# A change to a kernel

A Trainium2 kernel in raw Bass. Each change is traced through the code before it is run; then its result is given, and at the end why.

## The inputs

From the reference program:

~~~python
D_MODEL = 2048
BATCH = 1
SEQ = 256
DEPTH = 1
DEC_BATCH = 8
DEC_SEQ = 4
PAST_LEN = 2048
PAGE_SIZE = 128
HEAD_DIM = 128
N_HEADS_A = 8
N_HEADS_B = 8
N_KV_B = 2
HPG = N_HEADS_B // N_KV_B
D_A = N_HEADS_A * HEAD_DIM
D_B = N_HEADS_B * HEAD_DIM
D_KV_B = N_KV_B * HEAD_DIM
ROPE_DIM = HEAD_DIM // 4
ROPE_THETA = 500000.0
SB_QBLOCK = 128
CMP_LEN = 32
CMP_STRIDE = 16
SLC_BLOCK = 64
N_SELECT = 16
WINDOW = 512
NSA_QBLOCK = 32
WIN_QBLOCK = 128
FORCE_SCORE = 1.0e4
PEER_HEADS = 8
PEER_NKEYS = 128
PEER_N = PEER_NKEYS * PEER_NKEYS
PEER_QDIM = 256
PEER_TOPK = 16
PEER_TBLOCK = 128
ALPHA = (2 * DEPTH) ** 0.25
BETA = (8 * DEPTH) ** -0.25
LN_EPS = 1e-5
IN_SIZES = (D_A, D_A, D_A, D_B, D_KV_B, D_KV_B, D_KV_B, D_KV_B, D_KV_B, D_KV_B, 3 * N_HEADS_B)
VALUE_PARTS = (2, 5, 7, 9)
IN_COLS = 3 * D_A + D_B + 6 * D_KV_B + 3 * N_HEADS_B
kernel_name = "sb_nsa_peer_hybrid_step"
~~~

The reference program's inputs, by name, type and shape:

~~~text
x_prompt: float32 [1, 256, 2048]
x_sample: float32 [8, 4, 2048]
cache_a: float32 [1, 160, 128, 2, 8, 128]
cache_nsa: float32 [1, 160, 128, 4, 2, 128]
state_win: float32 [1, 8, 512, 2, 2, 128]
page_table: int32 [8, 16]
w_in: float32 [1, 2048, 5656]
cmp_pe_k: float32 [1, 32, 128]
cmp_w1_k: float32 [1, 32, 128, 128]
cmp_w2_k: float32 [1, 128, 128]
cmp_pe_v: float32 [1, 32, 128]
cmp_w1_v: float32 [1, 32, 128, 128]
cmp_w2_v: float32 [1, 128, 128]
w_out: float32 [1, 2048, 2048]
ln1_g: float32 [1, 2048]
ln1_b: float32 [1, 2048]
peer_w_query: float32 [1, 2048, 2048]
peer_sub_keys: float32 [1, 2, 128, 128]
peer_u: float32 [1, 16384, 2048]
peer_v: float32 [1, 16384, 2048]
ln2_g: float32 [1, 2048]
ln2_b: float32 [1, 2048]
~~~

## The kernel

This version passes the check below. Parts that the changes do not touch are left out, as marked.

~~~python
from contextlib import ExitStack, contextmanager
import numpy as np
import concourse.bass as bass
from concourse import mybir
F32 = mybir.dt.float32
U32 = mybir.dt.uint32
I32 = mybir.dt.int32
ALU = mybir.AluOpType
ACT = mybir.ActivationFunctionType
AX = mybir.AxisListType
P = 128
DM = 2048
KT = DM // P
NPROMPT = 256
NB, NT = 8, 4
NSMP = NB * NT
T = NPROMPT + NSMP
PAST, PAGE, NPAGE = 2048, 128, 16
HD = 128
NH = 8
NG, HPG = 2, 4
ROPE = 32
SEL_BLOCK, NSEL, NTOP = 64, 33, 16
WIN = 512
NCP = (NPROMPT - 32) // 16 + 1
NCS = (PAST + NT - 32) // 16 + 1
PTOK, PNEW = NPROMPT, NSMP
NGRP = T // NSMP
GROUPS_1 = 5
ROWS_1 = NSMP * (GROUPS_1 - 4)
TOK_1 = P + ROWS_1
ROWS_2 = T - TOK_1
ROWS_P = NPROMPT - TOK_1
# ... lines 34 to 39 left out
SCALE = 1.0 / float(np.sqrt(HD))
ALPHA = 2.0 ** 0.25
EPS = 1e-5
NEG = -1.0e30
# ... lines 44 to 46 left out
QA, KA, VA, QB, KC, VC, KS, VS, KW, VW = 0, 8, 16, 24, 32, 34, 36, 38, 40, 42
NM = 44
ORDER = ([QA + h for h in range(NH)] + [KC, KC + 1, VC, VC + 1] + [KA + h for h in range(NH)] + [VA + h for h in range(NH)]
         + [QB + h for h in range(NH)] + [KS, KS + 1, KW, KW + 1, VS, VS + 1, VW, VW + 1])
ROPED = [[KC, KC + 1], [QB + h for h in range(4)], [QB + h for h in range(4, NH)], [KS, KS + 1, KW, KW + 1]]
# ... lines 52 to 58 stand in the diff
_at = 0
for _name, _n in CONST_COLS.items():
    CONST_AT[_name] = _at
    _at += _n
NCONST = _at
def constants():
    c = np.zeros((P, NCONST), np.float32)
    def put(name, a):
        c[:a.shape[0], CONST_AT[name]:CONST_AT[name] + a.shape[1]] = a
# ... lines 68 to 86 left out
    rows = np.zeros((NSMP, 2, P))
# ... lines 88 to 93 left out
    put("win_add", np.where(np.arange(4)[None, :] <= row_t[:, None], NEG, 0.0))
    q = np.arange(2)[None, :, None] * P + p[:, None, None]
# ... lines 96 to 101 stand in the diff
    put("group", ((p[:, None] // 16 == p[None, :] // 16) & (p[:, None] % NT == p[None, :] % NT)).astype(np.float32))
    s = np.arange(NSEL)
# ... lines 104 to 118 left out
RING = 8
# ... lines 120 to 123 left out
SWAP_AT = {STEP[ms[-1]] + 2: n for n, ms in enumerate(ROPED)}
# ... lines 125 to 130 stand in the diff
TAPS = {taps_tick(kv, i) + piece: (kv, i, piece) for kv in range(2) for i in range(2 * NB) for piece in range(2)}
def item_ticks(after):
# ... lines 133 to 181 left out
    def __init__(self, slots):
        self.slot, self.full, self.used, self.room = {}, {}, {}, {}
        self.n, self.last, self.in_slot = 0, [-1] * slots, [0] * slots
# ... lines 185 to 192 left out
    def __init__(self):
        super().__init__(RING)
        order = []
        for step, m in enumerate(ORDER):
            order.append((("w_in", m), 1))
            for name, at in (("ak", AK_AT), ("av", AV_AT)):
                if step in at:
                    order += [((name, at[step], b4), 2) for b4 in range(4)]
        order += [(("av", i, b4), 2) for i in range(8, 16) for b4 in range(4)]
        order += [(("wo", k), 1) for k in range(16)]
        for key, dmas in order:
            self.add(key, self.n % RING, dmas)
        for k in range(16):
            self.add(("wq", k), k % 4, 1)
class Background(Items):
    def __init__(self):
        super().__init__(4)
        for i in range(4 * NB):
            self.add(("cmp", i // 16, i % 16), 2 + i % 2, 8)
        self.last[0] = self.last[1] = self.n - 1
        k = 0
        for h in range(2):
            for name, count, dmas in (("ks", 8, 8), ("kw", 2, 1), ("vs", 8, 8), ("vw", 2, 1)):
                for i in range(count):
                    self.add((name, h, i), k % 4, dmas)
                    k += 1
        self.attended = self.n
        for name in ("wo", "wq"):
            for i in range(16):
                self.add((name, i), k % 4, 1)
                k += 1
class Chain:
    def __init__(self, eng, sem):
        self.eng, self.sem, self.n, self.loop = eng, sem, 0, None
# ... lines 227 to 231 left out
    def do(self, ins):
        ins.then_inc(self.sem, 1)
        self.n += 1
        self.eng.wait_ge(self.sem, self.value())
    def tell(self, ins, sem, value):
        ins.then_inc(sem, 1)
        self.eng.wait_ge(sem, value)
# ... lines 239 to 247 left out
AT_CONST = 0
AT_SMALL = 2880
AT_H = AT_SMALL + 1344
AT_PROJ = AT_H + 3 * DM
AT_X = AT_PROJ + NM * T
AT_RING = AT_X + KT * T
AT_T = AT_RING + RING * 2048
# ... lines 255 to 257 left out
def hybrid_step(nc, dram, outs):
    stream, later_items = Stream(), Background()
    with ExitStack() as ctx:
        def sem(name):
            return ctx.enter_context(nc.semaphore(name))
        sb = ctx.enter_context(nc.sbuf_tensor("sb", [P, WORDS], F32))
        bank = [ctx.enter_context(nc.psum_tensor(f"bank{i}", [P, 512], F32)) for i in range(8)]
        def words(at, *shape):
            n = int(np.prod(shape))
            v = sb[:, at:at + n]
            if len(shape) == 1:
                return v
            names = " ".join("abcd"[:len(shape)])
            return v.rearrange(f"p ({names}) -> p {names}", **{"abcd"[i]: s for i, s in enumerate(shape)})
        const = {k: words(AT_CONST + a, CONST_COLS[k]) for k, a in CONST_AT.items()}
        ident, ones = const["ident"], const["ones"]
        _small = [AT_SMALL]
        def small(*shape):
            at = _small[0]
            _small[0] += int(np.prod(shape))
            assert _small[0] <= AT_H
# ... lines 279 to 288 stand in the diff
        soft = small(64)
# ... lines 290 to 292 left out
        ln = small(64)
        sub_keys = small(2, P)
        proj = words(AT_PROJ, NM, T)
        x_t = words(AT_X, KT, T)
# ... lines 297 to 303 stand in the diff
        x_pc, e_pc = words(AT_H, 256), words(AT_H + 256, 256)
# ... lines 305 to 321 left out
        dve_step, act_step = sem("dve_step"), sem("act_step")
# ... lines 323 to 344 left out
        v_b = words(AT_H + 2048, 2, 4, P)
        s_pr = [words(at, 2, 2, 2 * P) for at in (AT_H + 3072, AT_T + 6400)]
        p_pr_t = [words(at, 2, 2, 2, P) for at in (AT_H + 4096, AT_T + 7424)]
        p_prc_t = [words(AT_H + 5120 + 256 * k, 2, P) for k in range(2)]
        s_prc = [words(AT_H + 5632 + 32 * k, 2, 16) for k in range(2)]
        pr_max = [words(AT_H + 5696 + 6 * k, 6) for k in range(2)]
        pr_sum = [words(AT_H + 5708 + 6 * k, 6) for k in range(2)]
# ... lines 352 to 355 left out
        SPARSE_BANKS = (bank[2], bank[3]), (bank[6], bank[7])
        STICK_BANKS = (bank[4], bank[5]), (bank[6], bank[7]), (bank[2], bank[3]), (bank[6], bank[7])
        cmp_bank, out_bank = bank[4], bank[5]
        vp_turned, vp_in = sem("vp_turned"), sem("vp_in")
        pb_scored, pb_neg, pb_negc, pb_exp, pb_p, pb_turned, pb_turned_in, pb_cmp_in, pb_pv, pb_out = (sem(n) for n in (
            "pb_scored", "pb_neg", "pb_negc", "pb_exp", "pb_p", "pb_turned", "pb_turned_in", "pb_cmp_in", "pb_pv", "pb_out"))
# ... lines 362 to 368 stand in the diff
        o_a = words(AT_T, 2, 2, 512)
# ... lines 370 to 374 left out
        SPREAD_2 = {246 + k: (8 + k,) for k in range(8)}
# ... lines 376 to 389 stand in the diff
            at = _tail[0]
# ... lines 391 to 416 left out
        vcmp = words(AT_H + 4096, NB, NG * P)
# ... lines 418 to 438 left out
        tok_in, norm_in, sub_in = sem("tok_in"), sem("norm_in"), sem("sub_in")
        wo_evac, ln_mu, ln_sq, ln_var, ln_sd, h_in, h_turned, h_t_in = (sem(n) for n in (
            "wo_evac", "ln_mu", "ln_sq", "ln_var", "ln_sd", "h_in", "h_turned", "h_t_in"))
# ... lines 442 to 450 left out
        v_fresh_in, v_again, saved = sem("v_fresh_in"), sem("v_again"), sem("saved")
# ... lines 452 to 485 left out
        def _(sp):
# ... lines 487 to 528 left out
            def later_pages(key, first, table, chosen=range(8)):
                found = [page(sp, first + j) for j in chosen]
                rows, full = later_room(key)
                for j, pg in zip(chosen, found):
                    sp.dma_start(rows[:, 256 * j:256 * j + 256], table(pg).rearrange("a p n -> (a p) n")).then_inc(full, 16)
            def later_block(key, src):
# ... lines 535 to 540 stand in the diff
                                range(8) if kv == 0 and i < 2 else range(0, 8, 2))
                    if kv and i == 0:
                        sp.wait_ge(later_used, 16)
                        sp.dma_start(w1_one, dram["cmp_w1"][:, 1].rearrange("p (a l) e -> p a l e", a=2)).then_inc(w1_one_in, 16)
# ... lines 545 to 572 left out
        def _(act):
# ... lines 574 to 626 left out
            def values_out():
                for n in range(6):
# ... lines 629 to 636 stand in the diff
                    act.activation(s[:, n // 2, n % 2, 0:nk], s[:, n // 2, n % 2, 0:nk], ACT.Exp, bias=pr_max[u % 2][:, n:n + 1], scale=SCALE,
                                   accum_out=pr_sum[u % 2][:, n:n + 1]).then_inc(pb_exp, 1)
# ... lines 639 to 645 stand in the diff
                                   ).then_inc(pb_turned_in, 1)
            def stick_in(k):
                for j in range(2):
# ... lines 649 to 651 left out
                    act.activation(z_pr[k % 3][:, j], STICK_BANKS[k][j][:, 0:3 * P], ACT.Copy, scale=SCALE).then_inc(pa_z_in, 1)
# ... lines 653 to 672 left out
            stick_in(3)
# ... lines 674 to 682 stand in the diff
                act.activation(o_a[:, 1, c], bank[c][:, :], ACT.Copy).then_inc(o_a_in, 1)
            def norm_square(n, tt, c, junk):
                act.wait_ge(ln_mu, c)
                act.activation(junk[0:n], h_nat[0:n, tt, :], ACT.Square, bias=ln[0:n, 8 + tt:9 + tt],
                               accum_out=ln[0:n, 12 + tt:13 + tt]).then_inc(ln_sq, 1)
# ... lines 688 to 700 left out
            def exp_of_gates(tt, p):
                b = best_s[rows_of[tt], 32 * p:32 * p + 32]
                act.wait_ge(gate_arg, 4 * tt + p + 1)
                act.activation(b, b, ACT.Exp).then_inc(gate_e, 1)
            def gelu_exp16(r):
                act.wait_ge(act_arg, r + 1)
                act.activation(e16, u16, ACT.Exp, scale=-GELU_C).then_inc(act_e, 1)
            def replicate(g, q):
                if g == GROUPS_1 + 2:
# ... lines 710 to 715 stand in the diff
            def score_in(m, tt, count):
                act.wait_ge(s_mm, count)
                own = rows_of[tt]
                act.activation(s_key[tt][own, m, :], bank[5 if (m, tt) == (2, 1) else 2 + m % 2][own, P * tt:P * tt + P], ACT.Copy).then_inc(s_in, 1)
            def first_queries(m):
                act.wait_ge(wq_first, m + 1)
                act.activation(q_t[:, m % 2, 0:P], bank[(0, 5, 1)[m]][:, 0:P], ACT.Copy).then_inc(q_in, 1)
# ... lines 723 to 818 left out
            def background(t):
# ... lines 820 to 824 left out
                if t in CMP_EXP:
# ... lines 826 to 831 stand in the diff
                    pick_sums()
# ... lines 833 to 889 left out
            for t in range(SLOTS_ALL + LAG):
# ... lines 891 to 896 left out
# ... lines 897 to 902 stand in the diff
            act.wait_ge(ln_mu, 7)
            act.activation(words(AT_T, 512), end_rows, ACT.Square, bias=ln[:, 34:35], accum_out=ln[:, 35:36]).then_inc(ln_sq, 1)
            act.wait_ge(ln_var, 7)
            act.activation(ln[:, 37:38], ln[:, 36:37], ACT.Sqrt).then_inc(ln_sd, 1)
            act.wait_ge(y_ready, 4)
            for c in range(2, 4):
                act.dma_start(outs["out_y"][NPROMPT:T, 512 * c:512 * c + 512], end_rows[32 * c:32 * c + 32, :]).then_inc(y_out, 16)
        @block.tensor
        def _(pe):
# ... lines 912 to 1001 left out
            def sample_values(i, j, cs=range(2)):
                half, pp = i // 8, i % 8
                if pp % 2 == 0 and j == 0:
                    pe.wait_ge(z_t_in, 4 * half + pp // 2 + 1)
                if pp == 0 and j == 0:
                    if half:
                        pe.wait_ge(proj_evac, 2 + NM)
                    else:
                        pe.wait_ge(new_dve, 3)
                rows = [arrived("av", i, b4) for b4 in range(4)]
                for c in cs:
                    for b4 in range(4):
                        r = slice(32 * b4, 32 * b4 + 32)
                        mm = pe.matmul(bank[(0 if half else 6) + c][r, :], z_t[:, half, 2 * pp + j, r],
                                       rows[b4][:, 1024 * j + 512 * c:1024 * j + 512 * c + 512],
                                       start=(pp == 0 and j == 0), stop=(pp == 7 and j == 1))
                        if j == 1 and c == 1:
                            mm.then_inc(item_used, 1)
# ... lines 1020 to 1083 left out
            for h in range(NH):
# ... lines 1085 to 1130 stand in the diff
                    pe.wait_ge(new_dve, 5)
# ... lines 1132 to 1176 left out
            sample_values(11, 1)
# ... lines 1178 to 1194 stand in the diff
                for c in range(2):
# ... lines 1196 to 1443 left out
            def out_of(i):
# ... lines 1445 to 1457 stand in the diff
                if c == 0:
                    pe.wait_ge(h_in, 6)
# ... lines 1460 to 1496 left out
            def background(t):
                if t in CMP_TURN:
                    taps_turn(*CMP_TURN[t])
                if t in TAPS:
# ... lines 1501 to 1506 stand in the diff
                    pick_group()
# ... lines 1508 to 1581 left out
        def _(dve):
# ... lines 1583 to 1595 left out
            def gate_of_tokens():
                dve.wait_ge(gate_act, 3)
                ch.do(dve.tensor_scalar_add(smp_gate_tok[0:NSMP], gates_e[0:NSMP, 48:72], 1.0))
# ... lines 1599 to 1604 stand in the diff
                    own = gate_tmp[:, h].rearrange("p (h b) -> p h b", b=3)
# ... lines 1606 to 1608 left out
            def pad_queries():
                dve.wait_ge(proj_evac, 2 + NH)
# ... lines 1611 to 1715 left out
            for n in range(2):
                dve.wait_ge(v_turned, n + 1)
                dve.tensor_copy(v_fresh[0:NSMP, 4 * n:4 * n + 4, :],
# ... lines 1719 to 1733 stand in the diff
                    src = SPARSE_BANKS[u % 2][i][:, :].rearrange("p (r k) -> p r k", r=2)[:, :, 0:nk]
# ... lines 1735 to 1757 stand in the diff
                sv = s.rearrange("p h b n -> p (h b) n")[:, :, 0:nk]
# ... lines 1759 to 1771 stand in the diff
                dve.wait_ge(pa_z_in, 2 * k + 2)
                ch.tell(dve.scalar_tensor_tensor(out=e_pr[k % 3], in0=z, scalar=-1.0, in1=z, op0=ALU.mult, op1=ALU.min), pa_neg, k + 1)
            def stick_soft(k):
                sp = sp_pr[k % 3]
# ... lines 1776 to 1812 left out
            stick_out(3)
# ... lines 1814 to 1826 stand in the diff
                    if h % 4 == 0:
                        dve.wait_ge(o_a_t, 2 * half + h // 4 + 1)
                    rows = proj[:, QA + h, PTOK + 16 * half:PTOK + 16 * half + 16].rearrange("p (b t) -> p b t", t=NT)
                    own = bank[4 + 2 * half + h // 4][:, P * (h % 4):P * (h % 4) + P].rearrange("p (b h t) -> p b h t", b=4, h=NH)[:, :, h]
                    dve.tensor_tensor(rows, rows, own, ALU.add).then_inc(mix_a, 1)
            dve.wait_ge(rows_out, 64)
            ch.do(dve.memset(q_pad, 0.0))
            for g in range(NG):
                dst = q_pad[:, :, g, 16 * g:16 * g + 16].rearrange("p b (h t) -> p b h t", t=NT)
                src = proj[:, QB + HPG * g:QB + HPG * g + HPG, PTOK:T].rearrange("p h (b t) -> p b h t", t=NT)
                ch.do(dve.tensor_copy(dst, src))
            for n, m in enumerate((KS, KW)):
# ... lines 1839 to 1846 stand in the diff
            dve.wait_ge(tok_in, 32)
# ... lines 1848 to 1864 left out
            def norm_var(n, tt, c):
                dve.wait_ge(ln_sq, c)
# ... lines 1867 to 1873 stand in the diff
                dve.wait_ge(ln_sd, c)
# ... lines 1875 to 1881 stand in the diff
# ... lines 1882 to 2090 left out
            def second_rows(n):
# ... lines 2092 to 2094 left out
                hh = h_nat[0:ROWS_2, 2, 512 * n:512 * n + 512]
# ... lines 2096 to 2101 stand in the diff
                    cmp_gelu(*CMP_GELU[s])
# ... lines 2103 to 2208 left out
            dve.wait_ge(saved, 1)
            for s in range(SLOTS_ALL):
# ... lines 2211 to 2213 left out
                    collect(COLLECT[s])
# ... lines 2215 to 2220 stand in the diff
            dve.wait_ge(parts_in, 4)
            dve.wait_ge(norm_copied, 18)
            dve.wait_ge(v_used, SLOTS_ALL)
            ch.tell(dve.scalar_tensor_tensor(out=end_rows, in0=end_rows, scalar=ALPHA, in1=bank[(NGRP - 1) % 2][:, :], op0=ALU.mult, op1=ALU.add,
                                             accum_out=ln[:, 33:34]), group_out, 4 * NGRP - 3)
# ... lines 2226 to 2235 left out
        def _(pool):
# ... lines 2237 to 2249 left out
            pool.dma_start(outs["out_win_v"], dram["win_v"]).then_inc(rows_out, 16)
# ... lines 2251 to 2253 left out
            pool.dma_start(outs["out_a"], proj[:, KA:QB, :]).then_inc(rows_out, 16)
            pool.dma_start(outs["out_n"], proj[:, KC:NM, :]).then_inc(rows_out, 16)
            pool.wait_ge(o_a_t, 4)
            pool.wait_ge(mix_a, 16)
            pool.dma_start(h_nat[:, 0, :], dram["tokens"][0:P]).then_inc(tok_in, 16)
# ... lines 2259 to 2265 stand in the diff
                pool.indirect_dma_start(rows[j % 4], None, dram[table], bass.IndirectOffsetOnAxis(ap=idx, axis=0)).then_inc(full[j % 4], 16)
# ... lines 2267 to 2331 left out
    dram = {k: nc.dram_tensor("in_" + k, a.shape, _mybir.dt.from_np(a.dtype), kind="ExternalInput").ap()
            for k, a in arrays.items()}
# ... lines 2334 to 2350 left out
~~~

## The check

Each version is built for the chip and then run in the instruction-level simulator with its race detector on. The run must end, and the outputs must be finite and agree with the reference within bounds. A version can fail by a data race, a semaphore race, a deadlock, NaN or inf, wrong values, a read of memory that it has not written, or a refusal by the build. The simulator fills memory that was never written with NaN and refuses most reads of bytes that still belong to an earlier tile.

## Change 1, to the kernel above

~~~diff
--- before.py
+++ after.py
@@ -52,7 +52,7 @@
 STEP = {m: step for step, m in enumerate(ORDER)}
 VTILES = list(range(VA, VA + NH)) + [VS, VS + 1, VW, VW + 1]
 CONST_COLS = {"ident": 128, "ones": 128, "new_add": 64, "win_add": 4, "cmp_slc": 33, "group": 128, "lower": NSEL * NSEL,
-              "fold": 32, "iota16": 16,
+              "fold": 32, "iota16": 16, "strip_add": 32, "strip_cmp": 60,
               "suffix": 128, "swap": 128, "strict": 128, "causal": 256, "new_sb": 32, "cmp_add": 30, "cmp_mul": 30,
               "tok_row": 256, "head_row": 8}
 CONST_AT = {}
@@ -96,6 +96,9 @@
     seen = (np.arange(NCP)[None, None, :] * 16 + 31) <= q
     put("cmp_add", np.where(seen, 0.0, NEG).reshape(P, -1))
     put("cmp_mul", seen.astype(np.float32).reshape(P, -1))
+    put("strip_add", np.where(np.arange(32)[None, :] > p[:, None] % 32, NEG, 0.0))
+    at = P + 32 * np.arange(4)[None, :, None] + p[:, None, None] % 32
+    put("strip_cmp", np.where(np.arange(NCP)[None, None, :] * 16 + 31 <= at, 0.0, NEG).reshape(P, -1))
     i, j = np.arange(NCS)[:, None], np.arange(NSEL)[None, :]
     lo, hi = np.maximum(i * 16, j * SEL_BLOCK), np.minimum(i * 16 + 32, (j + 1) * SEL_BLOCK)
     put("cmp_slc", (np.maximum(hi - lo, 0) / 16).astype(np.float32))
@@ -125,6 +128,12 @@
 LAG = 19
 SLOTS_ALL = 32 * NGRP
 TAPS_AT = 10
+FULL_UNITS, EARLY_UNITS, UNITS = 4, 6, 12
+LATE_AT, LATE_STEP = 14, 6
+LATE = {LATE_AT + LATE_STEP * n: EARLY_UNITS + n for n in range(UNITS - EARLY_UNITS)}
+def late_ticks(after):
+    return {t + after: u for t, u in LATE.items()}
+LATE_MASK, LATE_EXP, LATE_NORM, LATE_TURN, LATE_PV, LATE_OUT = (late_ticks(n) for n in (1, 2, 3, 4, 5, 6))
 def taps_tick(kv, i):
     n = 2 * NB * kv + i
     return TAPS_AT + 5 * n // 2
@@ -279,10 +288,11 @@
             return words(at, *shape)
         prompt_kcmp = small(NG, 16)
         prompt_vcmp = small(NG, P)
+        cmp_pe = small(2, 32)
+        prompt_gate = small(2, 24)
         cmp_w2 = small(2, P)
-        cmp_pe = small(2, 32)
         pe_bias = small(2)
-        prompt_gate = small(2, 24)
+        strip_gate = small(4, NG, 3)
         smp_gate_tok = small(24)
         smp_gate = small(2, 3)
         gate_tmp = small(2, 24)
@@ -297,7 +307,7 @@
         ring = [words(AT_RING + 2048 * s, 2048) for s in range(RING)]
         def mix(kt):
             return proj[:, QA + kt, :] if kt < NH else proj[:, QB + kt - NH, :]
-        smp_mix_t = x_t[:, :, PTOK:T]
+        smp_mix_t = words(AT_X + 2 * DM, KT, NSMP)
         pe_prod = words(AT_H, 8, P)
         pe_quarter = words(AT_H + 1024, 4, P)
         pe_part = words(AT_H + 1536, 2, P)
@@ -362,7 +372,43 @@
         pa_z, pa_z_in, pa_neg, pa_log, pa_sp, pa_g, pa_arg, pa_exp, pa_w, pa_pv, pa_out = (sem(n) for n in (
             "pa_z", "pa_z_in", "pa_neg", "pa_log", "pa_sp", "pa_g", "pa_arg", "pa_exp", "pa_w", "pa_pv", "pa_out"))
         def prompt_unit(u):
-            return u // 4, (u // 2) % 2, 2 * (u % 2)
+            return (u // 2) % 2, 2 * (u % 2)
+        k_late = [[words(AT_PROJ + 5376 + 256 * g, 2 * P) for g in range(NG)], [words(AT_PROJ + 5888, 2 * P), words(AT_X + 2560, 2 * P)]]
+        v_late = words(AT_PROJ + 4352, 2, 4, P)
+        kcmp_late, vcmp_late = words(AT_X + 2816, NG, 16), words(AT_X + 2848, NG, P)
+        mix_2a = words(AT_CONST + CONST_AT["suffix"], NH, ROWS_P)
+        mix_2b = words(AT_CONST + CONST_AT["suffix"] + NH * ROWS_P, NG, ROWS_P // 32, HPG, 32)
+        strip_q, strip_q_in = words(AT_H + 5720, NG, HPG, 32), sem("strip_q_in")
+        def mix_2(kt, own):
+            return mix_2a[:, kt, own:own + 32] if kt < NH else mix_2b[:, (kt - NH) // HPG, own // 32, (kt - NH) % HPG, :]
+        def strip_unit(u):
+            return (u - FULL_UNITS) % 2, (u - FULL_UNITS) // 2
+        def exps_done(u):
+            return 5 * min(u, FULL_UNITS) + 3 * max(u - FULL_UNITS, 0)
+        class Strip:
+            def __init__(self, u):
+                self.g, self.j = strip_unit(u)
+                self.nk = P + 32 * (self.j + 1)
+                g, heads = self.g, slice(QB + HPG * self.g, QB + HPG * self.g + HPG)
+                if self.j == 0:
+                    k = u % 2
+                    self.q, self.out = strip_q[:, g], proj[:, heads, P:P + 32]
+                    self.k = [proj[:, KS + g, 0:self.nk], proj[:, KW + g, 0:self.nk]]
+                    self.v, self.kcmp, self.vcmp = v_b, prompt_kcmp, prompt_vcmp
+                    self.scores = SPARSE_BANKS[k][0]
+                    self.cmp, self.cmp_t, self.pv = cmp_bank[:, 0:NCP], cmp_bank[0:NCP, 0:P], out_bank[:, 0:P]
+                    self.s, self.p_t = s_pr[k][:, 0], p_pr_t[k][:, 0]
+                    self.sc, self.p_ct = s_prc[k][:, 0, 0:NCP], p_prc_t[k][0:NCP, 0]
+                    self.max, self.sum = pr_max[k], pr_sum[k]
+                else:
+                    self.q = self.out = mix_2b[:, g, self.j - 1]
+                    self.k = [k_late[n][g][:, 0:self.nk] for n in range(2)]
+                    self.v, self.kcmp, self.vcmp = v_late, kcmp_late, vcmp_late
+                    self.scores = bank[5]
+                    self.cmp, self.cmp_t, self.pv = bank[6][:, 0:NCP], bank[6][0:NCP, P:2 * P], bank[6][:, 2 * P:3 * P]
+                    self.s, self.p_t = words(AT_X, 2, 2 * P), words(AT_X + 512, 2, 2, P)
+                    self.p_ct, self.sc = words(AT_X + 1024, P)[0:NCP], words(AT_X + 1152, NCP)
+                    self.max, self.sum = words(AT_X + 1168, 6), words(AT_X + 1174, 6)
         z_t = words(AT_T, 2, NPAGE, P)
         z_nat = words(AT_T, 2, NPAGE * P)
         sp_nat, e_nat = words(AT_T + 4096, NPAGE * P), words(AT_T + 6144, NPAGE * P)
@@ -376,14 +422,13 @@
         SPREAD = {**SPREAD_1, **SPREAD_2}
         SPREAD_END = {254: 0, 255: 1}
         h_nat = words(AT_H, 3, DM)
-        h_t = x_t
-        norm = words(AT_PROJ + 2304, 2, DM)
+        h_t = words(AT_X, KT, TOK_1)
+        norm = [words(AT_PROJ + 2304, DM), words(AT_T + 6144, DM)]
         norm_2 = words(AT_PROJ + 2048, 2, DM)
         h_t2 = words(AT_PROJ + 2048, KT, ROWS_2)
-        mix_2 = words(AT_CONST + CONST_AT["suffix"], KT, ROWS_P)
         smp_norm = words(AT_PROJ, 2, DM)
         s_key = [words(AT_PROJ, 16, P), words(AT_H + DM, 16, P), words(AT_PROJ, 16, P)]
-        x_half = [words(AT_X, KT, T)[:, :, P * k:P * k + P] for k in range(2)]
+        x_half = [words(AT_X + DM * k, KT, P) for k in range(2)]
         h_rep0, h_rep1 = words(AT_H + 4096, KT, P), words(AT_PROJ + 2048, KT, P)
         _tail = [AT_PROJ + 6144]
         def tail(*shape):
@@ -535,6 +580,7 @@
                 rows, full = later_room(key)
                 sp.dma_start(rows, src).then_inc(full, 16)
             sp.wait_ge(saved, 1)
+            sp.wait_ge(h_in, 5)
             for kv in range(2):
                 for i in range(2 * NB):
                     later_pages(("cmp", kv, i), 8 * i, lambda pg: dram["nsa_t"][bass.ds(pg, 1), kv],
@@ -629,8 +675,26 @@
                     act.wait_ge(vp_turned, n + 1)
                     dst = (v_a[:, n // 2, 4 * (n % 2):4 * (n % 2) + 4] if n < 4 else v_b[:, n - 4])
                     act.activation(dst, bank[4 + n % 4][:, :].rearrange("p (a b) -> p a b", a=4), ACT.Copy).then_inc(vp_in, 1)
+            def strip_exps(u):
+                c = Strip(u)
+                act.wait_ge(pb_neg, u + 1)
+                for br in range(2):
+                    act.activation(c.s[:, br, 0:c.nk], c.scores[:, 2 * P * br:2 * P * br + c.nk], ACT.Exp, bias=c.max[:, br:br + 1], scale=SCALE,
+                                   accum_out=c.sum[:, 1 + br:2 + br]).then_inc(pb_exp, 1)
+                act.wait_ge(pb_negc, u + 1)
+                act.activation(c.sc, c.sc, ACT.Exp, scale=SCALE, accum_out=c.sum[:, 0:1]).then_inc(pb_exp, 1)
+            def strip_turned_in(u):
+                c = Strip(u)
+                for kt in range(2):
+                    rows = slice(0, P if kt == 0 else c.nk - P)
+                    act.wait_ge(pb_turned, 3 * u + 2)
+                    act.activation(c.p_t[rows, kt], c.scores[rows, 2 * P * kt:2 * P * kt + 2 * P].rearrange("p (a b) -> p a b", a=2), ACT.Copy
+                                   ).then_inc(pb_turned_in, 1)
             def sparse_exps(u):
-                nk = P * (prompt_unit(u)[0] + 1)
+                if u >= FULL_UNITS:
+                    strip_exps(u)
+                    return
+                nk = P
                 s, sc = s_pr[u % 2], s_prc[u % 2]
                 act.wait_ge(pb_neg, u + 1)
                 for n in range(4):
@@ -639,7 +703,10 @@
                 act.wait_ge(pb_negc, u + 1)
                 act.activation(sc[:, :, 0:NCP], sc[:, :, 0:NCP], ACT.Exp, scale=SCALE).then_inc(pb_exp, 1)
             def sparse_turned_in(u):
-                nk = P * (prompt_unit(u)[0] + 1)
+                if u >= FULL_UNITS:
+                    strip_turned_in(u)
+                    return
+                nk = P
                 for br in range(2):
                     act.wait_ge(pb_turned, 3 * u + br + 1)
                     act.activation(p_pr_t[u % 2][:, br].rearrange("p k h n -> p (k h n)")[:, 0:2 * nk], SPARSE_BANKS[u % 2][br][:, 0:2 * nk], ACT.Copy
@@ -674,9 +741,9 @@
             stick_log(3)
             sparse_exps(0)
             stick_exp(3)
-            for u in range(8):
+            for u in range(EARLY_UNITS):
                 sparse_turned_in(u)
-                if u < 7:
+                if u < EARLY_UNITS - 1:
                     sparse_exps(u + 1)
             act.wait_ge(item_used, stream.used["av", 15, 3])
             for c in range(2):
@@ -710,6 +777,8 @@
                     act.wait_ge(later_used, later_items.n)
                 elif g >= 4:
                     act.wait_ge(rep_used, g - 1)
+                elif g == 2:
+                    act.wait_ge(pb_pv, UNITS)
                 tile, own = place(g)
                 src = h_nat[own, tile, :].rearrange("p (a b) -> p a b", a=KT)
                 act.activation(replica(g)[32 * q:32 * q + 32], src, ACT.Copy).then_inc(rep_in, 1)
@@ -826,6 +895,8 @@
                     cmp_exp_of(*CMP_EXP[t])
                 if t in CMP_OUT:
                     cmp_out(*CMP_OUT[t])
+                if t in LATE_EXP:
+                    strip_exps(LATE_EXP[t])
                 if t == PICK_AT + 4:
                     pick_exps()
                 elif t == PICK_AT + 10:
@@ -897,6 +968,8 @@
                 background(t)
                 if LAG - 1 <= t < SLOTS_ALL + LAG - 1:
                     diagonal_of(t - LAG + 1)
+                if t in LATE_TURN:
+                    strip_turned_in(LATE_TURN[t])
                 for item in ODD_PAGES.get(t, ()):
                     odd_rows(*item)
             act.activation(ln[:, 40:41], ones[:, 0:1], ACT.Sqrt)
@@ -1085,46 +1158,89 @@
                 mm = pe.matmul(bank[3][:, NSMP * h:NSMP * h + NSMP], v_fresh[0:NSMP, h, :], z_new[0:NSMP, h, :], start=True, stop=True,
                                skip_group_check=True)
             mm.then_inc(new_pe, 1)
+            def strip_scores(u):
+                c = Strip(u)
+                for br in range(2):
+                    pe.matmul(c.scores[:, 2 * P * br:2 * P * br + c.nk], c.q.rearrange("p h t -> p (h t)"), c.k[br], start=True, stop=True, skip_group_check=True)
+                pe.matmul(c.cmp, c.q.rearrange("p h t -> p (h t)"), c.kcmp[:, c.g, 0:NCP], start=True, stop=True, skip_group_check=True).then_inc(pb_scored, 1)
+            def strip_turned(u):
+                c = Strip(u)
+                pe.wait_ge(pb_p, 2 * u + 2)
+                for kt in range(2):
+                    n = P if kt == 0 else c.nk - P
+                    for br in range(2):
+                        at = 2 * P * kt + P * br
+                        mm = pe.transpose(c.scores[0:n, at:at + P], c.s[:, br, P * kt:P * kt + n], ident)
+                    mm.then_inc(pb_turned, 1)
+            def strip_turned_cmp(u):
+                c = Strip(u)
+                pe.transpose(c.cmp_t, c.sc, ident).then_inc(pb_turned, 1)
+            def strip_values(u):
+                c = Strip(u)
+                pe.wait_ge(pb_turned_in, 2 * u + 2)
+                pe.wait_ge(pb_cmp_in, u + 1)
+                pe.wait_ge(pb_out, u)
+                for kt in range(2):
+                    n = P if kt == 0 else c.nk - P
+                    for br in range(2):
+                        pe.matmul(c.pv, c.v[0:n, kt, 2 * br + c.g, :], c.p_t[0:n, kt, br], start=(kt == 0 and br == 0), stop=False, skip_group_check=True)
+                pe.matmul(c.pv, c.vcmp[0:NCP, c.g, :], c.p_ct, start=False, stop=True, skip_group_check=True).then_inc(pb_pv, 1)
+            def late_scores(u):
+                if u == EARLY_UNITS:
+                    pe.wait_ge(saved, 1)
+                else:
+                    pe.wait_ge(pb_turned_in, 2 * u)
+                    pe.wait_ge(pb_out, u)
+                strip_scores(u)
             def sparse_scores(u):
-                qt, g, h0 = prompt_unit(u)
-                nk = P * (qt + 1)
                 if u < 2:
                     pe.wait_ge(pa_out, (6, 8)[u])
                 else:
                     pe.wait_ge(pb_turned_in, 2 * (u - 1))
                     pe.wait_ge(pb_cmp_in, u - 1)
+                if u >= FULL_UNITS:
+                    pe.wait_ge(strip_q_in, NG)
+                    strip_scores(u)
+                    return
+                g, h0 = prompt_unit(u)
+                nk = P
                 for i in range(2):
-                    q = proj[:, QB + HPG * g + h0 + i, P * qt:P * qt + P]
+                    q = proj[:, QB + HPG * g + h0 + i, 0:P]
                     bk = SPARSE_BANKS[u % 2][i]
                     pe.matmul(bk[:, 0:nk], q, proj[:, KS + g, 0:nk], start=True, stop=True, skip_group_check=True)
                     pe.matmul(bk[:, 256:256 + nk], q, proj[:, KW + g, 0:nk], start=True, stop=True, skip_group_check=True)
                     mm = pe.matmul(cmp_bank[:, 16 * i:16 * i + NCP], q, prompt_kcmp[:, g, 0:NCP], start=True, stop=True, skip_group_check=True)
                 mm.then_inc(pb_scored, 1)
             def sparse_turned(u):
-                qt = prompt_unit(u)[0]
+                if u >= FULL_UNITS:
+                    strip_turned(u)
+                    return
                 pe.wait_ge(pb_p, 2 * u + 2)
                 for br in range(2):
-                    for kt in range(qt + 1):
-                        for i in range(2):
-                            at = P * (2 * kt + i)
-                            mm = pe.transpose(SPARSE_BANKS[u % 2][br][:, at:at + P], s_pr[u % 2][:, i, br, P * kt:P * kt + P], ident)
+                    for i in range(2):
+                        mm = pe.transpose(SPARSE_BANKS[u % 2][br][:, P * i:P * i + P], s_pr[u % 2][:, i, br, 0:P], ident)
                     mm.then_inc(pb_turned, 1)
             def sparse_turned_cmp(u):
-                if u < 7:
+                if u < EARLY_UNITS - 1:
                     pe.wait_ge(pb_negc, u + 2)
+                if u >= FULL_UNITS:
+                    strip_turned_cmp(u)
+                    return
                 for i in range(2):
                     mm = pe.transpose(cmp_bank[0:NCP, P * i:P * i + P], s_prc[u % 2][:, i, 0:NCP], ident)
                 mm.then_inc(pb_turned, 1)
             def sparse_values(u):
-                qt, g, h0 = prompt_unit(u)
+                if u >= FULL_UNITS:
+                    strip_values(u)
+                    return
+                g, h0 = prompt_unit(u)
                 pe.wait_ge(pb_turned_in, 2 * u + 2)
                 pe.wait_ge(pb_cmp_in, u + 1)
                 if u:
                     pe.wait_ge(pb_out, u)
                 out = out_bank[:, 0:2 * P]
                 for br in range(2):
-                    for kt in range(qt + 1):
-                        pe.matmul(out, v_b[:, kt, 2 * br + g, :], p_pr_t[u % 2][:, br, kt], start=(br == 0 and kt == 0), stop=False)
+                    pe.matmul(out, v_b[:, 0, 2 * br + g, :], p_pr_t[u % 2][:, br, 0], start=(br == 0), stop=False)
                 pe.matmul(out, prompt_vcmp[0:NCP, g, :], p_prc_t[u % 2][0:NCP], start=False, stop=True).then_inc(pb_pv, 1)
             def stick_scores(k):
                 if k == 2:
@@ -1178,17 +1294,16 @@
             stick_values(3)
             sample_values(12, 0)
             sparse_scores(1)
-            for u in range(8):
+            for u in range(EARLY_UNITS):
                 sparse_turned(u)
-                if u < 7:
-                    sample_values((25 + u) // 2, (25 + u) % 2, (0,))
+                sample_values((25 + u) // 2, (25 + u) % 2, (0,))
                 sparse_turned_cmp(u)
-                if u < 7:
-                    sample_values((25 + u) // 2, (25 + u) % 2, (1,))
-                if u < 6:
+                sample_values((25 + u) // 2, (25 + u) % 2, (1,))
+                if u < EARLY_UNITS - 2:
                     sparse_scores(u + 2)
                 sparse_values(u)
-            pe.wait_ge(pb_out, 8)
+            sample_values(15, 1)
+            pe.wait_ge(pb_out, EARLY_UNITS)
             pe.wait_ge(pa_out, 8)
             for half in range(2):
                 pe.wait_ge(o_a_in, 2 * half + 2)
@@ -1445,13 +1560,14 @@
                 n, kq = i // 4, i % 4
                 w = later_arrived(("wo", i)).rearrange("p (k c) -> p k c", k=4)
                 if i == 0:
+                    pe.wait_ge(pb_out, UNITS)
                     pe.wait_ge(mix_nsa, 4)
                     pe.wait_ge(turned_in, 12)
                 for kt in range(4):
                     at = 4 * kq + kt
                     first, last = kq == 0 and kt == 0, kq == 3 and kt == 3
                     for own in range(0, ROWS_2, 32):
-                        rows = mix_2[:, at, own:own + 32] if own < ROWS_P else smp_mix_t[:, at, :]
+                        rows = mix_2(at, own) if own < ROWS_P else smp_mix_t[:, at, :]
                         mm = pe.matmul(bank[2 + n][own:own + 32, :], rows, w[:, kt, :], start=first, stop=last, skip_group_check=True)
                 mm.then_inc(later_used, 1)
             def turn_second(c):
@@ -1501,6 +1617,13 @@
                     taps(*TAPS[t])
                 if t in CMP_SECOND:
                     second(*CMP_SECOND[t])
+                if t in LATE_TURN:
+                    strip_turned(LATE_TURN[t])
+                    strip_turned_cmp(LATE_TURN[t])
+                if t in LATE_PV:
+                    strip_values(LATE_PV[t])
+                if t in LATE:
+                    late_scores(LATE[t])
                 if t == PICK_AT:
                     pick_scores()
                 elif t == PICK_AT + 8:
@@ -1599,6 +1722,10 @@
                 ch.tell(dve.reciprocal(smp_gate_tok[0:NSMP], smp_gate_tok[0:NSMP]), gate_tok, 1)
                 ch.do(dve.tensor_scalar_add(gate_tmp, gates_e[:, 0:48].rearrange("p (a b) -> p a b", a=2), 1.0))
                 ch.do(dve.reciprocal(prompt_gate, gate_tmp))
+                for j in range(4):
+                    own = prompt_gate[32 * j:32 * j + 32, 1].rearrange("p (g h b) -> p g h b", g=NG, h=HPG)
+                    for h in range(HPG):
+                        ch.do(dve.tensor_copy(strip_gate[32 * h:32 * h + 32, j], own[:, :, h, :]))
             def gate_of_rows():
                 dve.wait_ge(gate_rows, 1)
                 for h in range(2):
@@ -1719,15 +1846,48 @@
                                 bank[3 - n][0:NSMP, :].rearrange("p (a b) -> p a b", a=4)).then_inc(v_fresh_in, 1)
             dve.wait_ge(new_pe, 3)
             ch.tell(dve.tensor_copy(proj[:, QA:QA + NH, PTOK:T], bank[3][:, 0:256].rearrange("p (h n) -> p h n", h=NH)), new_dve, 5)
+            for g in range(NG):
+                dve.tensor_copy(strip_q[:, g], proj[:, QB + HPG * g:QB + HPG * g + HPG, P:TOK_1]).then_inc(strip_q_in, 1)
             causal = const["causal"]
             cmp_add = const["cmp_add"].rearrange("p (q n) -> p q n", q=2)
             cmp_mul = const["cmp_mul"].rearrange("p (q n) -> p q n", q=2)
             strict = const["strict"][:, None, None, :].to_broadcast([P, 2, 2, P])
             def diagonal(t):
                 return t.rearrange("p h (a n) -> p h a n", a=3)[:, :, 0:3:2, :]
+            def strip_mask(u):
+                c = Strip(u)
+                dve.wait_ge(pb_scored, u + 1)
+                scores = c.scores.rearrange("p (r k) -> p r k", r=2)
+                diag_keys = scores[:, :, c.nk - 32:c.nk]
+                ch.do(dve.tensor_tensor(diag_keys, diag_keys, const["strip_add"][:, None, :].to_broadcast([P, 2, 32]), ALU.add))
+                ch.do(dve.tensor_reduce(c.max[:, 0:2], scores[:, :, 0:c.nk], AX.X, ALU.max))
+                ch.tell(dve.tensor_scalar(c.max[:, 0:2], c.max[:, 0:2], -SCALE, None, ALU.mult), pb_neg, u + 1)
+                ch.do(dve.tensor_tensor(c.sc, c.cmp, const["strip_cmp"][:, NCP * c.j:NCP * c.j + NCP], ALU.add))
+                ch.do(dve.tensor_reduce(c.max[:, 2:3], c.sc, AX.X, ALU.max))
+                ch.tell(dve.tensor_scalar(c.sc, c.sc, c.max[:, 2:3], None, ALU.subtract), pb_negc, u + 1)
+            def strip_norm(u):
+                c = Strip(u)
+                dve.wait_ge(pb_exp, exps_done(u + 1))
+                f = c.sum[:, 0:3]
+                ch.do(dve.tensor_scalar_max(f, f, 1e-30))
+                ch.do(dve.reciprocal(f, f))
+                ch.do(dve.tensor_tensor(f, f, strip_gate[:, c.j, c.g, :], ALU.mult))
+                s = c.s[:, :, 0:c.nk]
+                ch.tell(dve.tensor_tensor(s, s, c.sum[:, 1:3, None].to_broadcast([P, 2, c.nk]), ALU.mult), pb_p, 2 * u + 1)
+                ch.tell(dve.tensor_scalar(c.sc, c.sc, c.sum[:, 0:1], None, ALU.mult), pb_p, 2 * u + 2)
+            def strip_cmp_in(u):
+                c = Strip(u)
+                dve.wait_ge(pb_turned, 3 * u + 3)
+                dve.tensor_copy(c.p_ct, c.cmp_t).then_inc(pb_cmp_in, 1)
+            def strip_out(u):
+                c = Strip(u)
+                dve.wait_ge(pb_pv, u + 1)
+                ch.tell(dve.tensor_copy(c.out, c.pv.rearrange("p (a b) -> p a b", a=HPG)), pb_out, u + 1)
             def sparse_mask(u):
-                qt, g, h0 = prompt_unit(u)
-                nk = P * (qt + 1)
+                if u >= FULL_UNITS:
+                    strip_mask(u)
+                    return
+                nk = P
                 s, mx = s_pr[u % 2], pr_max[u % 2]
                 dve.wait_ge(pb_scored, u + 1)
                 for i in range(2):
@@ -1735,23 +1895,26 @@
                     ch.do(dve.tensor_tensor(s[:, i, :, 0:nk], src, causal[:, None, 2 * P - nk:].to_broadcast([P, 2, nk]), ALU.add))
                 src = cmp_bank[:, 0:32].rearrange("p (h n) -> p h n", n=16)[:, :, 0:NCP]
                 sc = s_prc[u % 2][:, :, 0:NCP]
-                ch.do(dve.tensor_tensor(sc, src, cmp_add[:, qt, None, :].to_broadcast([P, 2, NCP]), ALU.add))
+                ch.do(dve.tensor_tensor(sc, src, cmp_add[:, 0, None, :].to_broadcast([P, 2, NCP]), ALU.add))
                 ch.do(dve.tensor_reduce(mx[:, 0:4].rearrange("p (a b) -> p a b", a=2), s[:, :, :, 0:nk], AX.X, ALU.max))
                 ch.tell(dve.tensor_scalar(mx[:, 0:4], mx[:, 0:4], -SCALE, None, ALU.mult), pb_neg, u + 1)
                 ch.do(dve.tensor_reduce(mx[:, 4:6], sc, AX.X, ALU.max))
                 ch.tell(dve.tensor_tensor(sc, sc, mx[:, 4:6, None].to_broadcast([P, 2, NCP]), ALU.subtract), pb_negc, u + 1)
             def sparse_norm(u):
-                qt, g, h0 = prompt_unit(u)
-                nk = P * (qt + 1)
+                if u >= FULL_UNITS:
+                    strip_norm(u)
+                    return
+                g, h0 = prompt_unit(u)
+                nk = P
                 s, sums = s_pr[u % 2], pr_sum[u % 2]
                 sc = s_prc[u % 2][:, :, 0:NCP]
                 dve.wait_ge(pb_exp, 5 * u + 5)
-                ch.do(dve.tensor_tensor(sc, sc, cmp_mul[:, qt, None, :].to_broadcast([P, 2, NCP]), ALU.mult))
+                ch.do(dve.tensor_tensor(sc, sc, cmp_mul[:, 0, None, :].to_broadcast([P, 2, NCP]), ALU.mult))
                 ch.do(dve.tensor_reduce(sums[:, 4:6], sc, AX.X, ALU.add))
                 ch.do(dve.tensor_scalar_max(sums, sums, 1e-30))
                 ch.do(dve.reciprocal(sums, sums))
                 at = 3 * (HPG * g + h0)
-                gate = prompt_gate[:, qt, at:at + 6].rearrange("p (h b) -> p h b", b=3)
+                gate = prompt_gate[:, 0, at:at + 6].rearrange("p (h b) -> p h b", b=3)
                 f = sums[:, 0:4].rearrange("p (h b) -> p h b", b=2)
                 ch.do(dve.tensor_tensor(f, f, gate[:, :, 1:3], ALU.mult))
                 ch.do(dve.tensor_tensor(sums[:, 4:6], sums[:, 4:6], gate[:, :, 0], ALU.mult))
@@ -1759,13 +1922,19 @@
                 ch.tell(dve.tensor_tensor(sv, sv, sums[:, 0:4, None].to_broadcast([P, 4, nk]), ALU.mult), pb_p, 2 * u + 1)
                 ch.tell(dve.tensor_tensor(sc, sc, sums[:, 4:6, None].to_broadcast([P, 2, NCP]), ALU.mult), pb_p, 2 * u + 2)
             def sparse_cmp_in(u):
+                if u >= FULL_UNITS:
+                    strip_cmp_in(u)
+                    return
                 dve.wait_ge(pb_turned, 3 * u + 3)
                 dve.tensor_copy(p_prc_t[u % 2][0:NCP], cmp_bank[0:NCP, 0:256].rearrange("p (a b) -> p a b", a=2)).then_inc(pb_cmp_in, 1)
             def sparse_out(u):
-                qt, g, h0 = prompt_unit(u)
+                if u >= FULL_UNITS:
+                    strip_out(u)
+                    return
+                g, h0 = prompt_unit(u)
                 dve.wait_ge(pb_pv, u + 1)
                 at = QB + HPG * g + h0
-                ch.tell(dve.tensor_copy(proj[:, at:at + 2, P * qt:P * qt + P], out_bank[:, 0:2 * P].rearrange("p (a b) -> p a b", a=2)),
+                ch.tell(dve.tensor_copy(proj[:, at:at + 2, 0:P], out_bank[:, 0:2 * P].rearrange("p (a b) -> p a b", a=2)),
                         pb_out, u + 1)
             def stick_neg(k):
                 z = z_pr[k % 3]
@@ -1814,13 +1983,13 @@
             sparse_mask(1)
             sparse_cmp_in(0)
             sparse_norm(1)
-            for u in range(8):
-                if u < 6:
+            for u in range(EARLY_UNITS):
+                if u < EARLY_UNITS - 2:
                     sparse_mask(u + 2)
                 sparse_out(u)
-                if u < 7:
+                if u < EARLY_UNITS - 1:
                     sparse_cmp_in(u + 1)
-                if u < 6:
+                if u < EARLY_UNITS - 2:
                     sparse_norm(u + 2)
             for half in range(2):
                 for h in range(NH):
@@ -1839,8 +2008,16 @@
                 ch.do(dve.tensor_copy(k_new[:, n], proj[:, m:m + NG, PTOK:T]))
             dve.wait_ge(mix_a, 16)
             ch.do(dve.tensor_copy(smp_mix_t[:, 0:NH, :], proj[:, QA:QA + NH, PTOK:T]))
-            for k, m in enumerate((QA, QB)):
-                ch.do(dve.tensor_copy(mix_2[:, NH * k:NH * k + NH, :], proj[:, m:m + NH, TOK_1:NPROMPT]))
+            ch.do(dve.tensor_copy(kcmp_late, prompt_kcmp))
+            ch.do(dve.tensor_copy(vcmp_late[0:NCP], prompt_vcmp[0:NCP]))
+            for n, m in enumerate((KS, KW)):
+                for g in range(NG):
+                    ch.do(dve.tensor_copy(k_late[n][g], proj[:, m + g, 0:NPROMPT]))
+            ch.do(dve.tensor_copy(v_late, v_b))
+            ch.do(dve.tensor_copy(mix_2a, proj[:, QA:QA + NH, TOK_1:NPROMPT]))
+            for g in range(NG):
+                late = proj[:, QB + HPG * g:QB + HPG * g + HPG, TOK_1:NPROMPT].rearrange("p h (j t) -> p j h t", t=32)
+                ch.do(dve.tensor_copy(mix_2b[:, g], late))
             dve.wait_ge(v_again, 1)
             ch.do(dve.memset(v_new, 0.0))
             ch.tell(dve.tensor_copy(v_new[0:NSMP], bank[2][0:NSMP, :].rearrange("p (a b) -> p a b", a=4)), saved, 1)
@@ -1867,7 +2044,7 @@
                 v = ln[0:n, 12 + tt:13 + tt]
                 ch.tell(dve.tensor_scalar(v, v, 1.0 / DM, EPS, ALU.mult, ALU.add), ln_var, c)
             def norm_gain(n, tt, gain, part):
-                ch.do(dve.scalar_tensor_tensor(out=part[0:n], in0=h_nat[0:n, tt, :], scalar=ln[0:n, 8 + tt:9 + tt], in1=gain[0:n, 0, :],
+                ch.do(dve.scalar_tensor_tensor(out=part[0:n], in0=h_nat[0:n, tt, :], scalar=ln[0:n, 8 + tt:9 + tt], in1=gain[0][0:n],
                                                op0=ALU.add, op1=ALU.mult))
             def norm_offset(n, tt, gain, part, c, done, count, pieces):
                 sd = ln[0:n, 16 + tt:17 + tt]
@@ -1875,7 +2052,7 @@
                 ch.do(dve.reciprocal(sd, sd))
                 for k in range(pieces):
                     at = slice(DM // pieces * k, DM // pieces * (k + 1))
-                    ch.tell(dve.scalar_tensor_tensor(out=h_nat[0:n, tt, at], in0=part[0:n, at], scalar=sd, in1=gain[0:n, 1, at],
+                    ch.tell(dve.scalar_tensor_tensor(out=h_nat[0:n, tt, at], in0=part[0:n, at], scalar=sd, in1=gain[1][0:n, at],
                                                      op0=ALU.mult, op1=ALU.add), done, count + k)
             def norm_scale(n, tt, gain, c, done, count):
                 x, sd, mu = h_nat[0:n, tt, :], ln[0:n, 16 + tt:17 + tt], ln[0:n, 8 + tt:9 + tt]
@@ -2096,6 +2273,12 @@
                 ch.tell(dve.scalar_tensor_tensor(out=hh, in0=hh, scalar=ALPHA, in1=bank[2 + n][0:ROWS_2, :], op0=ALU.mult, op1=ALU.add,
                                                  accum_out=ln[0:ROWS_2, 28 + n:29 + n]), wo_evac, 8 + n + 1)
             def background(s):
+                if s in LATE_OUT:
+                    strip_out(LATE_OUT[s])
+                if s in LATE_MASK:
+                    strip_mask(LATE_MASK[s])
+                if s in LATE_NORM:
+                    strip_norm(LATE_NORM[s])
                 if s in CMP_SUM:
                     cmp_sums(*CMP_SUM[s])
                 if s in CMP_GELU:
@@ -2215,6 +2398,8 @@
                 if s >= 18 and s % 16 == 2:
                     act_finish(s // 16 - 1)
                 gather_dot(s)
+                if s in LATE_TURN:
+                    strip_cmp_in(LATE_TURN[s])
                 if s % 16 == 15:
                     act_start(s // 16)
             act_finish(2 * NGRP - 1)
@@ -2259,7 +2444,7 @@
             pool.dma_start(h_nat[0:ROWS_1, 1, :], dram["tokens"][P:TOK_1]).then_inc(tok_in, 16)
             pool.wait_ge(rows_out, 64)
             for i in range(2):
-                pool.dma_start(norm[:, i, :], dram["norms"][i:i + 1, :].to_broadcast([P, DM])).then_inc(norm_in, 16)
+                pool.dma_start(norm[i], dram["norms"][i:i + 1, :].to_broadcast([P, DM])).then_inc(norm_in, 16)
             pool.wait_ge(chosen, 1)
             pool.wait_ge(item_used, stream.used["wo", 15])
             def gather(table, rows, idx, full, j):
~~~

### Trace

1. The hunks in order.
 - Constants: adds `strip_add` (32 columns) and `strip_cmp` (60) ahead of `suffix`.
 - Tick tables: adds `LATE` and the unit counts.
 - Small area: moves `cmp_pe` and `prompt_gate`, adds `strip_gate`.
 - `smp_mix_t`: becomes a packed tile at AT_X + 4096.
 - Names: adds `k_late`, `v_late`, `kcmp_late`, `vcmp_late`, `mix_2a`, `mix_2b`, `strip_q` and class `Strip` (banks 5 and 6 for late units).
 - Layout: repacks `h_t`, `norm` and `x_half`.
 - Sync queue: adds a wait on `h_in` 5.
 - ACT: adds `strip_exps`, `strip_turned_in` and a wait on `pb_pv` in `replicate`.
 - PE: adds the strip functions, cuts the early loop from 8 to 6 units, adds `pb_out` UNITS before the second output projection.
 - DVE: adds strip gates, masks, norms and outputs, and the copies into the late buffers.
 - Pool: changes the `norm` destination.

2. Constants, by words. 128+128+64+4+33+128+1089+32+16 = 1622, so `strip_add` is 1622–1654, `strip_cmp` is 1654–1714 and `suffix` starts at 1714. The total is 2710, below AT_SMALL = 2880. `mix_2a` has 8·96 = 768 words, 1714–2482; `mix_2b` has 2·3·4·32 = 768, 2482–3250. The two strip masks lie below 1714 and survive for the late units.

3. Does `mix_2b` damage the small area, 2880–3250? `prompt_kcmp` is 2880–2912, `prompt_vcmp` 2912–3168, `cmp_pe` 3168–3232, `prompt_gate` 3232–3280. `kcmp_late` and `vcmp_late` are copied by `ch.do` before the `mix_2b` copy. `prompt_gate` is last used by full units, and by the `strip_gate` copies that follow its reciprocal, all earlier on DVE. `cmp_pe` feeds `pe_bias` on lines that are left out. `cmp_w2` now starts at 3280, clear of the end. The printed readers are safe.

4. Early strips, u = 4 and 5. `strip_unit(4)` is (0, 0) and `strip_unit(5)` is (1, 0). nk = 160. `strip_q` is AT_H + 5720 to 5976, just after `pr_sum[1]`, which ends at 5720. The producer is `dve.tensor_copy(strip_q[:, g], ...)` with an increment; PE closes it with `pe.wait_ge(strip_q_in, NG)`. The masked add in place on PSUM is fp32 on VectorE with one PSUM input, which the Trainium skill on PSUM allows.

5. Counts. `exps_done(u + 1)` is 20 at u = 3, 23 at u = 4 and 44 at u = 11; ACT issues five increments per full unit and three per strip. `pb_turned` stays at three per unit: two from the kt loop, one from the compressed transpose. `pb_turned_in` is two per unit, which agrees with `2 * u + 2`. In `strip_turned_in` both copies wait for 3u + 2, so both transposes of the bank are done.

6. The sample value schedule. The old loop ran indices 25..31 in 7 trips; the new one runs 25..30 in 6, and `sample_values(15, 1)` adds the 31st. All are issued, so `item_used` keeps its total.

7. Late schedule. `LATE` is {14: 6, 20: 7, 26: 8, 32: 9, 38: 10, 44: 11}. For u = 6: score at 14, mask 15, exp 16, norm 17, turn 18, values 19, out 20. At tick 20 PE wants `pb_out` 7 before unit 7, and DVE gives it at slot 20. The last values are at tick 49. Whether `replicate(2, q)` is called by ACT after tick 49, or banks 5 and 6 are free of the taps, rests on lines left out; nothing is decided from them.

8. Late buffers, by address.
 - `v_late`: AT_PROJ + 4352–5376.
 - `k_late`: AT_PROJ + 5376–6144 and AT_X + 2560–2816.
 - `kcmp_late`: AT_X + 2816–2848.
 - `vcmp_late`: AT_X + 2848–3104.
 - `norm[0]`: AT_PROJ + 2304–4352, clear of `v_late`.
 - `h_t`: AT_X to 2560, clear of the key copy.
 - `smp_mix_t`: AT_X + 4096–4608, the end of the region.

 The AT_PROJ destinations were key and value tiles 15 to 21 of `proj`, which DVE overwrites only after `dve.wait_ge(rows_out, 64)`. The destinations hold.

9. The sources of those copies. Is each one still intact when DVE reads it? `proj[:, m + g, 0:NPROMPT]` for KS and KW lies at tiles 34 and 38 up, above the new copies. `v_b` differs: it is `words(AT_H + 2048, 2, 4, P)`, so AT_H + 2048–3072. `h_nat = words(AT_H, 3, DM)`, so `h_nat[:, 1, :]` is AT_H + 2048–4096. Same words, on partitions 0 to 31 of the token load.

10. Who writes `h_nat` tile 1, and when? Pool runs `pool.wait_ge(o_a_t, 4)`, `pool.wait_ge(mix_a, 16)`, then `pool.dma_start(h_nat[:, 0, :], ...)` and at once `pool.dma_start(h_nat[0:ROWS_1, 1, :], dram["tokens"][P:TOK_1])`. The wait `pool.wait_ge(rows_out, 64)` comes after it, so does not hold it.

11. Where is the DVE read? `mix_a` reaches 16 with the sixteenth add of the `half`/`h` loop. Only then does DVE go on: the wait on `rows_out` 64, the memset of `q_pad`, the query copies, `k_new`, the wait on `mix_a` 16, `smp_mix_t`, the two compressed copies, four `k_late` copies, and at last `ch.do(dve.tensor_copy(v_late, v_b))`. The event that lets the DMA start precedes the read by a whole run of instructions.

12. Does any other edge order them? The DMA waits on nothing that follows `v_late`; `saved` is raised later still and Pool does not wait for it before this load. DVE's wait `dve.wait_ge(tok_in, 32)` stands after the copy and orders later reads only. `rows_out` counts output DMAs, not this copy. Pool and DVE are separate queues, and by the Trainium skill's architecture page they meet only through semaphores. The DMA write and the DVE read of AT_H + 2048–3072, partitions 0–31, are unordered.

13. In the version before, all eight units ended before the mix: the last `sparse_out` preceded the adds, so `mix_a` 16 implied `v_b` dead. The change extends its life past that gate without moving the gate. If the DMA lands first, `v_late` rows 0 to 31 hold token embeddings, and every late strip's values are wrong as well.

14. Remaining places. `norm[1]` at AT_T + 6144–8192 covers `s_pr[1]` and `p_pr_t[1]`; unit 5 finished with them before `mix_a` 16, and the load is behind that wait. The reader indexes `gain[0][0:n]`, matching the list.

15. Weighing. The certain fault on every schedule is the missing order between the token load and the `v_late` copy; wrong values are a consequence that depends on which lands first. The hidden tick of `replicate(2, q)` is only a possibility. The forecast is a data race in SBUF on `v_b` against `h_nat` tile 1.

Verdict before the run: it fails with a data race (chance of passing: 6 in 100).

### Result

The version failed with a data race.

~~~text
RaceCondition: Single-core race (core 0)
READ(sb) without proper synchronization with prior op WRITE(sb) that updates tok_in to 32, but this READ only waited on tok_in >= 0. The prior op is SDMA packets on SWDGE queue 0 (qPoolDynamic) engines 0,1,2,3,4,5,6,7,8,9,10,11,12,13,14,15 (#12 on engine 0).
Prior Instruction I-23899 :  PL DMACopy out=[dt.float32@sb_set+6272:[[53200, 32], [1, 2048]]] in=[dt.float32@in_tokens_set+262144:[[2048, 32], [1, 2048]]] queue=qPoolDynamic mode=Copy oob_is_err=True cce_op=AluOpType.bypass single_packet=False ant_dge_precooked=False  update:S[tok_in]+=16
Current Instruction I-20538 : DVE TensorCopy wait:S[dve_step]>=177 out=[dt.float32@sb_set+14720:[[53200, 128], [1, 1024]]] in=[dt.float32@sb_set+6272:[[53200, 128], [1, 1024]]]  update:S[dve_step]++1
~~~

## Trying a fix

Steps 9 to 12 found this fault: `v_b` at sb word 6272 is the source of DVE I-20538, and Pool I-23899 loads `h_nat` tile 1 there. The load needs an edge from the copy; `saved` supplies it, and `dve.wait_ge(tok_in, 32)` follows `saved`.

~~~diff
--- before.py
+++ after.py
@@ -2442,4 +2442,5 @@
             pool.wait_ge(mix_a, 16)
             pool.dma_start(h_nat[:, 0, :], dram["tokens"][0:P]).then_inc(tok_in, 16)
+            pool.wait_ge(saved, 1)
             pool.dma_start(h_nat[0:ROWS_1, 1, :], dram["tokens"][P:TOK_1]).then_inc(tok_in, 16)
             pool.wait_ge(rows_out, 64)
~~~

`saved` rises on DVE after `v_late` has completed through `ch.do`, so the load can no longer reach `v_b` first. No count or address changes. The new wait could deadlock only if `v_again` needed the tile 1 load or the norm loads behind it, which is unlikely, since DVE awaits `v_again` before `tok_in`. The larger risk is a second fault in the late units, whose use of banks 5 and 6 and of AT_X rests on left-out lines. Chance of passing: 82 in 100.

The patched version passed the check.

The patched version passed in the simulator and was not run on a chip. The patch cures the fault with an existing semaphore that stands somewhat later than needed: `saved` also follows the `mix_2a` and `mix_2b` copies, the wait for `v_again`, the memset of `v_new` and its copy. The tile 1 token load and the `norms` loads behind it can no longer overlap with those instructions. The forecast's deadlock argument guessed at the left-out raise of `v_again`; the run ended.

## Why change 1 failed

The deciding rule, from the architecture page of the Trainium skill, is that engines synchronize only through semaphores. In the kernel before the change the gate was enough: the last `sparse_out` preceded the adds that raise `mix_a`, so `v_b` was dead by then. A chip could be harmed: if the load lands first, `v_late` rows 0 to 31 take token data (likely, not run).

The trace in hindsight. The forecast of the trace was right, and steps 9 to 12 decided it.

Step 9 is false in "tiles 34 and 38 up": KS is 36 and KW is 40. Its "above the new copies" holds only for the copies in the AT_PROJ region: those at AT_X + 2560 and up lie above the sources. The sources are clear of both. Step 14 is false in "covers `s_pr[1]` and `p_pr_t[1]`": `norm[1]` ends at AT_T + 8192, while `p_pr_t[1]` runs from AT_T + 7424 to AT_T + 8448 and is covered only in part. Step 5 is false in "both transposes of the bank": `strip_turned` issues four into it, two for each `kt`, and the wait for 3u + 2 covers all four.

Step 7 left `replicate(2, q)` and the banks to unseen lines, and step 3 left the `cmp_pe` reader. Step 8 leans on `rows_out` 64, whose DMAs are not all printed. The patched version's pass settles these doubts in the simulator only.

To carry over. When a change adds a later read of an aliased buffer, find the next writer of those bytes and check that its waits, directly or through other waits, order it after the new read has completed, not merely after the old last use.
